# A change to a kernel

A Trainium2 kernel in raw Bass. Each change is traced through the code before it is run; then its result is given, and at the end why.

## The inputs

From the reference program:

~~~python
D_MODEL = 1024
BATCH = 1
SEQ = 128
DEPTH = 1
DEC_BATCH = 1
DEC_SEQ = 1024
PAST_LEN = 128
GRID_W = 64
ML_HEADS = 4
ML_DK = 128
ML_DV = 128
ML_WIDTH = ML_HEADS * ML_DV
HG_HEADS = 4
HG_DK = 128
HG_DV = 128
HG_WIDTH = HG_HEADS * HG_DV
AT_HEADS = 8
AT_KV_HEADS = 2
AT_GROUP = AT_HEADS // AT_KV_HEADS
AT_HD = 64
AT_WIDTH = AT_HEADS * AT_HD
N_BRANCH = 3
BRANCH_W = ML_WIDTH
FFN_HIDDEN = -(-8 * D_MODEL // (3 * 256)) * 256
CHUNK = 64
Q_BLOCK = 128
ROPE_THETA = 10000.0
EPS = 1e-6
IN_SIZES = (ML_HEADS * ML_DK, ML_HEADS * ML_DK, ML_WIDTH, ML_WIDTH, 2 * 2 * ML_HEADS,
            HG_HEADS * HG_DK, 2 * HG_HEADS * HG_DK, HG_WIDTH, HG_WIDTH,
            AT_HEADS * AT_HD, AT_KV_HEADS * AT_HD, AT_KV_HEADS * AT_HD, N_BRANCH * D_MODEL)
IN_COLS = 2 * ML_HEADS * ML_DK + 2 * ML_WIDTH + 4 * ML_HEADS + 3 * HG_HEADS * HG_DK + 2 * HG_WIDTH + (AT_HEADS + 2 * AT_KV_HEADS) * AT_HD + N_BRANCH * D_MODEL
~~~

The reference program's inputs, by name, type and shape:

~~~text
x_prompt: float32 [1, 128, 1024]
x_sample: float32 [1, 1024, 1024]
c: float32 [1, 1024]
cache_k: float32 [1, 1, 128, 2, 64]
cache_v: float32 [1, 1, 128, 2, 64]
state_ml_C: float32 [1, 1, 2, 4, 128, 128]
state_ml_n: float32 [1, 1, 2, 4, 128]
state_ml_m: float32 [1, 1, 2, 4]
state_hg_S: float32 [1, 1, 2, 4, 128, 128]
c_ctx: float32 [1024]
w_ada: float32 [1, 1024, 6144]
b_ada: float32 [1, 6144]
norm1_g: float32 [1, 1024]
norm2_g: float32 [1, 1024]
w_in: float32 [1, 1024, 8464]
ml_gate_b: float32 [1, 2, 2, 4]
ml_norm_g: float32 [1, 512]
hg_lb_logits: float32 [1, 2, 512]
hg_norm_g: float32 [1, 512]
q_norm_g: float32 [1, 64]
k_norm_g: float32 [1, 64]
w_branch: float32 [1, 3, 512, 1024]
w_out: float32 [1, 1024, 1024]
w_ffn_in: float32 [1, 1024, 5632]
w_ffn_out: float32 [1, 2816, 1024]
final_g: float32 [1024]
~~~

## The kernel

This version passes the check below. Parts that the changes do not touch are left out, as marked.

~~~python
from contextlib import ExitStack
import concourse.bass as bass
import numpy as np
from concourse import mybir
F32 = mybir.dt.float32
F32R = mybir.dt.float32r
I32 = mybir.dt.int32
BF16 = mybir.dt.bfloat16
ALU = mybir.AluOpType
ACT = mybir.ActivationFunctionType
AX = mybir.AxisListType
P = 128
D = 1024
KD = D // P
CTX, LAT = 128, 1024
T = CTX + LAT
NT = T // P
TH = T // 3
# ... lines 19 to 24 left out
FFN = 2816
NH = FFN // P
EPS = 1e-6
HALF = 256
UNIT = KD * HALF
NTB = 5
# ... lines 31 to 33 left out
GR = 32 + 4
# ... lines 35 to 37 left out
def three_passes(pe, out, lhs, rhs, first, last):
    for n, (a, b) in enumerate(HL):
        mm = pe.matmul(out, lhs[a], rhs[b], start=first and n == 0, stop=last and n == 2)
    return mm
class Core:
    pass
class Phase:
    def __init__(self, nc, tag):
        self.nc, self.tag, self.stack, self.sems = nc, tag, ExitStack(), []
    def __enter__(self):
        return self
    def __exit__(self, *a):
        self.stack.__exit__(*a)
        self.nc.clear_and_free_semaphores(self.sems)
        self.nc.all_engine_barrier()
    def sb(self, name, shape, dt=F32):
        return self.stack.enter_context(self.nc.sbuf_tensor(f"{self.tag}_{name}", shape, dt))
    def sem(self, name):
        handle = self.nc.alloc_semaphore(f"{self.tag}_{name}")
        self.sems.append(handle)
        return handle
    def block(self):
        return self.stack.enter_context(self.nc.Block())
class Chain:
    def __init__(self, eng, sem):
        self.eng, self.sem, self.n = eng, sem, 0
# ... lines 64 to 79 left out
        mm = pe.matmul(g.ps[r, bank, :], g.sc[:, k, :], w[:, k, :], start=k < 4, stop=k >= KD - 4)
# ... lines 81 to 83 left out
        mm = pe.matmul(cols[:, 8 * b + 2 * t:8 * b + 2 * t + 2], row[:, t * P:t * P + P], g.sel[:], start=True, stop=True)
# ... lines 85 to 87 left out
    bias = g.vcol[:, b0:b0 + 16].unsqueeze(2).broadcast_to([P, 16, 2])
# ... lines 89 to 93 left out
def front(nc, g):
    io, ps = g.io, g.ps
    WL = 2 * P
    WK = WL + 16
    NR = 2
    GROUPS = ((0, 1), (1, 4), (5, 4))
    with Phase(nc, "prj") as ph:
        with nc.sbuf_tensor("prj_xt", [P, NT, D], F32) as xt:
# ... lines 102 to 107 left out
        raw = [ph.sb(f"raw{i}", [P, UNIT]) for i in range(NR)]
        w = [[ph.sb(f"w{n}{i}", [P, KD * 512], F32R) for i in range(2)] for n in ("hi", "lo")]
        stage = ph.sb("tst", [P, 6 * 512])
        tst = [stage[:, 512 * i:512 * i + 512] for i in range(6)]
        junk = stage[:, 1024:2048]
# ... lines 113 to 115 left out
        ss, ms, rstd, half = (ph.sb(n, [P, NT]) for n in ("ss", "ms", "rstd", "half"))
        grow = ph.sb("grow", [98, 512])
        bias, m0 = ph.sb("bias", [GR, 2]), ph.sb("m0", [GR, 1])
# ... lines 119 to 122 left out
        rows_in, pool, squared, rstd_done = ph.sem("rows_in"), ph.sem("pool"), ph.sem("squared"), ph.sem("rstd_done")
        x_in = [ph.sem(f"x_in{i}") for i in range(4)]
# ... lines 125 to 134 left out
        dve, gin, cleared, kept, mg_done = (ph.sem(n) for n in ("dve", "gin", "cleared", "kept", "mg_done"))
# ... lines 136 to 162 left out
        block = ph.block()
        @block.sync
        def _(sp):
            def load(u, src, width):
                if u >= NR:
                    if kinds[u - NR] == "w":
                        sp.wait_ge(lo_done, w_count(u - NR))
                    else:
                        sp.wait_ge(ada_used, a_count(u - NR))
                sp.dma_start(raw[u % NR][:, 0:width], src).then_inc(raw_in[u % NR], 16)
# ... lines 173 to 229 left out
        def _(gp):
            gp.memset(g.ident[:], 0.0).then_inc(pool, 1)
            gp.memset(half[:], -0.5).then_inc(pool, 1)
            gp.wait_ge(pool, 1)
            gp.affine_select(out=g.ident[:], in_=g.ident[:], compare_op=ALU.not_equal, fill=1.0,
                             base=0, pattern=[[-1, P]], channel_multiplier=1).then_inc(ident_done, 1)
            gp.memset(g.sc[:], 0.0).then_inc(sc_clear, 1)
            gp.memset(mg[:], 0.0).then_inc(cleared, 1)
            for n, (t0, nt) in enumerate(GROUPS):
                gp.wait_ge(squared, t0 + nt)
                gp.tensor_scalar(ms[:, t0:t0 + nt], ss[:, t0:t0 + nt], 1.0 / D, EPS, ALU.mult, ALU.add).then_inc(pool, 1)
                gp.wait_ge(pool, 3 + n)
                gp.tensor_tensor(rstd[:, t0:t0 + nt], ms[:, t0:t0 + nt], half[:, t0:t0 + nt], ALU.pow).then_inc(rstd_done, 1)
            gp.wait_ge(turned, 24)
            gp.memset(keep[:], 1.0).then_inc(kept, 1)
            gp.wait_ge(kept, 1)
            gp.memset(keep[0:HEADS, 0:T:P], 0.0).then_inc(kept, 1)
            gp.memset(keep[32:GR, P - 1:T:P], 0.0).then_inc(kept, 1)
# ... lines 248 to 369 left out
            def square(i):
                if i:
                    act.wait_ge(squared, i)
                act.activation(junk, xt[:, i, :], ACT.Square, accum_out=ss[:, i:i + 1]).then_inc(squared, 1)
# ... lines 374 to 571 left out
        self.g, self.first, self.count, self.banks = g, first, count, banks
        self.raw = [ph.sb(f"graw{i}", [P, KD, P]) for i in range(2)]
        self.w = [[ph.sb(f"gw{n}{i}", [P, KD, P], F32R) for i in range(2)] for n in ("hi", "lo")]
# ... lines 575 to 577 left out
        self.hi, self.lo, self.mm, self.ev = (ph.sem(n) for n in ("ghi", "glo", "gmm", "gev"))
        self.at = {"PE": 0, "ACT": 0, "DVE": 0, "SP": 0}
    def _next(self, who, n, most):
        lo = self.at[who]
        self.at[who] = min(lo + n, most)
        return range(lo, self.at[who])
    def load(self, sp, n):
        for j in self._next("SP", n, self.count):
            if j >= 2:
                sp.wait_ge(self.lo, j - 1)
            src = self.g.io["w_bg"][self.first + j].rearrange("p (k n) -> p k n", k=KD)
            sp.dma_start(self.raw[j % 2][:], src).then_inc(self.raw_in[j % 2], 16)
# ... lines 590 to 633 left out
def mlstm(nc, g):
    io, ps = g.io, g.ps
    V1 = DK + 1
    SC, TR, CA, CB, YT, CT = range(6)
    OUT = (4, 0, 4)
    with Phase(nc, "mls") as ph:
# ... lines 640 to 655 left out
        ss, ms, rstd, half = (ph.sb(n, [P, NT]) for n in ("ss", "ms", "rstd", "half"))
# ... lines 657 to 659 left out
        sem = {n: ph.sem(n) for n in ("const", "r6", "wsl", "mol", "mask", "misc", "cols", "dx", "wsx", "qw", "smm", "pw",
                                      "kt", "kw", "cmm", "st", "omm", "dve", "y", "sq", "ss", "ms", "rstd", "yn", "ytm",
                                      "yte", "yout", "cout")}
        gates = Gates(g, ph, 0, 12, (6, 7))
        groups = range(3)
        block = ph.block()
# ... lines 666 to 725 left out
                gp.wait_ge(sem["ms"], h + 1)
                gp.tensor_tensor(rstd[:], ms[:], half[:], ALU.pow).then_inc(sem["rstd"], 1)
# ... lines 728 to 733 left out
                    pe.wait_ge(sem["pw"], 6 * h + 2 * n)
# ... lines 735 to 753 left out
            def out(h, n):
                s = h % 2
                if n == 2:
                    pe.wait_ge(sem["y"], 3 * h + 1)
                for d in range(2):
                    for j in range(3):
                        t = 3 * n + j
                        c = slice(t * P, t * P + P)
                        to = ps[:, OUT[n] + d, j * V1:j * V1 + V1]
                        mm = pe.matmul(to, ub[s][:, d, c], va[s][:, t, :], start=True, stop=t == 0)
                        if t:
                            mm = pe.matmul(to, wsb[:, d, c], st[:, d, t, :], start=False, stop=True)
                    mm.then_inc(sem["omm"], 1)
# ... lines 767 to 787 left out
                pe.wait_ge(sem["pw"], 6 * h + 6)
# ... lines 789 to 839 left out
                        act.wait_ge(sem["ss"], 3 * h + n)
# ... lines 841 to 843 left out
                act.wait_ge(sem["ss"], 3 * h + 3)
                act.activation(ms[:], ss[:], ACT.Copy, bias=EPS, scale=1.0 / DK).then_inc(sem["ms"], 1)
# ... lines 846 to 866 left out
        def _(v):
            link = Chain(v, sem["dve"])
            QS = DK ** -0.5
# ... lines 870 to 877 left out
                                               op0=ALU.mult, op1=ALU.mult).then_inc(sem["pw"], 1)
# ... lines 879 to 934 left out
                        v.wait_ge(sem["ms"], h)
                    v.tensor_reduce(ss[:, three], sq[:], AX.X, ALU.add).then_inc(sem["ss"], 1)
                gates.split(v, 2)
                v.wait_ge(sem["rstd"], h + 1)
# ... lines 939 to 947 left out
def hgrn(nc, g):
    io, ps = g.io, g.ps
    LEVELS = 8
    OUT = (4, 5, 6)
    with Phase(nc, "hgr") as ph:
# ... lines 953 to 964 left out
        ss, ms, rstd, half = (ph.sb(n, [P, NT]) for n in ("ss", "ms", "rstd", "half"))
# ... lines 966 to 968 left out
        sem = {n: ph.sem(n) for n in ("const", "mask", "hfl", "gates", "ini", "lmm", "pc", "upd", "far", "diag", "ktm", "kte",
                                      "smm", "dve", "omm", "sq", "ss", "ms", "rstd", "yn", "ytm", "yte", "yout", "cout", "st")}
        gates = Gates(g, ph, 12, 12, (7,))
        block = ph.block()
# ... lines 973 to 978 left out
            def load(h):
                s = h % 2
                if h >= 2:
                    sp.wait_ge(sem["yout"], 16 * (h - 1))
                tok = lambda c: g.tok_dram[:, h * P + c:h * P + c + P].rearrange("(t p) v -> p t v", p=P)
                for dst, src in ((q[s][:], g.feat_dram[(h + R_HQ) * P:(h + R_HQ) * P + P, :]),
                                 (va[s][:], tok(C_HI)), (hg[s][:], tok(C_HG)),
                                 (s0[s][:, 0, :], io["hg_s0"][0, h * P:h * P + P, :]),
                                 (s0[s][:, 1, :], io["hg_s0"][1, h * P:h * P + P, :]),
                                 (gn[s][:], io["hg_g"][h * P:h * P + P, :])):
                    sp.dma_start(dst, src).then_inc(loaded[s], 16)
# ... lines 990 to 1009 left out
        def _(gp):
            gp.memset(half[:], -0.5).then_inc(sem["const"], 1)
            gp.memset(ad[:], 0.0).then_inc(sem["const"], 1)
            gp.memset(am[:], 0.0).then_inc(sem["const"], 1)
            for h in range(HEADS):
                gp.wait_ge(sem["st"], 6 * h + 6)
                for d in range(2):
                    gp.dma_start(g.outs["hg_s"][d, h * P:h * P + P, :], st[:, d, 0, :]).then_inc(sem["cout"], 16)
                for n in range(3):
                    three = slice(3 * n, 3 * n + 3)
                    gp.wait_ge(sem["ms"], 3 * h + n + 1)
                    gp.tensor_tensor(rstd[:, three], ms[:, three], half[:, three], ALU.pow).then_inc(sem["rstd"], 1)
            gp.wait_ge(sem["cout"], 32 * HEADS)
# ... lines 1023 to 1133 left out
        def _(act):
# ... lines 1135 to 1140 left out
            def work(h):
# ... lines 1142 to 1166 left out
                for n in range(3):
                    for d in range(2):
                        m = 2 * n + d
                        first = 3 * n if d == 0 else 6 - 3 * n
# ... lines 1171 to 1178 left out
                    act.wait_ge(sem["ss"], 3 * h + n + 1)
                    act.activation(ms[:, 3 * n:3 * n + 3], ss[:, 3 * n:3 * n + 3], ACT.Copy, bias=EPS, scale=1.0 / DK
                                   ).then_inc(sem["ms"], 1)
# ... lines 1182 to 1199 left out
        def _(v):
# ... lines 1201 to 1209 left out
            def work(h):
# ... lines 1211 to 1240 left out
                for n in range(3):
                    for d in range(2):
                        m = 2 * n + d
                        first = 3 * n if d == 0 else 6 - 3 * n
# ... lines 1245 to 1271 left out
                        v.wait_ge(sem["ms"], 3 * h - 2 + n)
                    v.tensor_reduce(ss[:, three], sq[:], AX.X, ALU.add).then_inc(sem["ss"], 1)
# ... lines 1274 to 1279 left out
                    v.wait_ge(sem["rstd"], 3 * h + n + 1)
# ... lines 1281 to 1292 left out
def attention(nc, g):
    io, ps = g.io, g.ps
# ... lines 1295 to 1298 left out
    QS = HD ** -0.5
    with Phase(nc, "att") as ph:
# ... lines 1301 to 1304 left out
        kt = [ph.sb(f"kt{n}", [P, KV, NK * P], F32R) for n in ("hi", "lo")]
# ... lines 1306 to 1330 left out
        sem = {n: ph.sem(n) for n in names.split()}
        block = ph.block()
# ... lines 1333 to 1336 left out
        def _(sp):
            tok = lambda c, w: g.tok_dram[:, c:c + w].rearrange("(t p) v -> p t v", p=P)
            with nc.allow_non_contiguous_dma(reason="rows of 64 values"):
                sp.dma_start(kn[:].rearrange("p t h d -> p t (h d)"), tok(C_AK, KV * HD)).then_inc(sem["load"], 16)
# ... lines 1341 to 1364 left out
        def _(gp):
# ... lines 1366 to 1399 left out
        def _(pe):
# ... lines 1401 to 1471 left out
            def group(i, kv, more):
# ... lines 1473 to 1511 left out
        def _(act):
# ... lines 1513 to 1528 left out
            for c in range(AH):
                act.activation(prc[:, c * P:c * P + P], ps[:, 4 + c // G, c % G * P:c % G * P + P], ACT.Exp,
                               bias=mxc[:, c:c + 1], scale=QS).then_inc(sem["cex"], 1)
# ... lines 1532 to 1547 left out
            def group(i, kv, more):
                n = 2 * i + kv
                if more:
                    queries(use(i, 0 if kv == 0 else 3), 1 - kv)
                for j in range(NT):
                    act.wait_ge(sem["s2"], 9 * n + j + 1)
                    act.wait_ge(sem["pv"], 9 * n + j + 1)
                    act.activation(pt[j % 3][:], ps[:, ST + j % 3, :], ACT.Exp, scale=QS).then_inc(sem["ex"], 1)
                    if j == 3 and kv == 0:
                        output(use(i, 1), i)
                if more:
                    shifts(use(i, 2 if kv == 0 else 4), 1 - kv)
# ... lines 1560 to 1569 left out
        def _(v):
# ... lines 1571 to 1573 left out
            v.wait_ge(sem["load"], 64)
# ... lines 1575 to 1692 left out
def blend(nc, g):
    io, ps = g.io, g.ps
    KB, NB = 4, 3
    with Phase(nc, "mrg") as ph:
        ys = [g.ys0[:], g.zb[:, 0:8 * T].rearrange("p (k t) -> p k t", t=T)]
        raw = [g.wraw[:, 2048 * s:2048 * s + 2048] for s in range(2)]
# ... lines 1699 to 1706 left out
        free = g.merged[:].rearrange("p k t -> p (k t)")
        xin, x1, xs, hm = ([free[:, (2 * n + i) * D:(2 * n + i + 1) * D] for i in range(2)] for n in range(4))
        hm = [x.rearrange("p (k n) -> p k n", k=KD) for x in hm]
        junk = free[:, 8 * D:9 * D]
        ss, ms, rstd = (ph.sb(n, [P, NT]) for n in ("ss", "ms", "rstd"))
        half = ph.sb("half", [P, 1])
        y_in = [ph.sem(f"y_in{k}") for k in range(KB)]
        w_in = [ph.sem(f"w_in{i}") for i in range(2)]
        bg_in = [ph.sem(f"bg_in{i}") for i in range(4)]
        wo_in = [ph.sem(f"wo_in{i}") for i in range(4)]
        x_in = [ph.sem(f"x_in{i}") for i in range(2)]
        x_out = [ph.sem(f"x_out{i}") for i in range(2)]
        y_hi, y_lo, w_hi, w_lo, wo_hi, wo_lo = (ph.sem(n) for n in ("y_hi", "y_lo", "w_hi", "w_lo", "wo_hi", "wo_lo"))
        mm_done, taken, bg_sig, summed, m_hi, m_lo = (ph.sem(n) for n in ("mm_done", "taken", "bg_sig", "summed", "m_hi", "m_lo"))
        dve, g_in, o_mm, gated, x1_done, squared = (ph.sem(n) for n in ("dve", "g_in", "o_mm", "gated", "x1_done", "squared"))
        pool, rstd_done, xs_done, turned = (ph.sem(n) for n in ("pool", "rstd_done", "xs_done", "turned"))
        scaled, h_full, h_hi, h_lo = (ph.sem(n) for n in ("scaled", "h_full", "h_hi", "h_lo"))
        ahead, next_hi = ph.sem("ahead"), ph.sem("next_hi")
        block = ph.block()
        @block.sync
        def _(sp):
# ... lines 1728 to 1755 left out
        def _(gp):
            gp.memset(half[:], -0.5).then_inc(pool, 1)
            for n in range(8 * NB):
                if n >= 4:
                    gp.wait_ge(taken, n - 3)
                gp.dma_start(bg[n % 4], g.bg_dram[n * P:n * P + P, :]).then_inc(bg_in[n % 4], 16)
            for i in range(NT):
                gp.wait_ge(squared, i + 1)
                gp.tensor_scalar(ms[:, i:i + 1], ss[:, i:i + 1], 1.0 / D, EPS, ALU.mult, ALU.add).then_inc(pool, 1)
                gp.wait_ge(pool, i + 2)
                gp.tensor_tensor(rstd[:, i:i + 1], ms[:, i:i + 1], half[:], ALU.pow).then_inc(rstd_done, 1)
        @block.scalar
        def _(act):
            def branch_hi(n, k):
                act.wait_ge(y_in[k], 16 * n)
                act.activation(ys[n % 2][:, k, :], ys[n % 2][:, KB + k, :].bitcast(F32), ACT.Copy).then_inc(y_hi, 1)
            def weight_hi(n, s):
                act.wait_ge(w_in[s], 16 * n)
                act.wait_ge(mm_done, 8 * n + 4 * s - 4)
                act.activation(w[0][s], raw[s], ACT.Copy).then_inc(w_hi, 1)
            def out_hi(k):
                act.wait_ge(wo_in[k % 4], 16 * (k // 4) + 16)
                act.wait_ge(mm_done, 16 if k < 4 else 20 if k < 6 else 24)
                act.activation(wo[k][0], quarter[k % 4], ACT.Copy).then_inc(wo_hi, 1)
            def merged_hi(k):
                act.wait_ge(summed, k + 1)
                act.wait_ge(mm_done, 24)
                act.activation(h[0][:, k, :], g.merged[:, k, :], ACT.Copy).then_inc(m_hi, 1)
# ... lines 1784 to 1805 left out
            def square(i):
                act.wait_ge(x1_done, i + 1)
                act.dma_start(g.x1_dram[i * P:i * P + P, :], x1[i % 2]).then_inc(x_out[i % 2], 16)
                if i:
                    act.wait_ge(squared, i)
                act.activation(junk, x1[i % 2], ACT.Square, accum_out=ss[:, i:i + 1]).then_inc(squared, 1)
                act.wait_ge(rstd_done, i + 1)
                if i >= 2:
                    act.wait_ge(turned, i - 1)
                act.activation(xs[i % 2], x1[i % 2], ACT.Copy, scale=rstd[:, i:i + 1]).then_inc(xs_done, 1)
            def split(i):
                act.wait_ge(h_full, i + 1)
                act.activation(h[0][:, :, i * P:i * P + P], hm[i % 2][:], ACT.Copy).then_inc(h_hi, 1)
# ... lines 1819 to 1824 left out
            act.activation(g.wt[:, 0, :], raw[0], ACT.Copy).then_inc(next_hi, 1)
# ... lines 1826 to 1829 left out
        def _(v):
            link = Chain(v, dve)
            def branch_lo(n, k):
                x = ys[n % 2]
                v.wait_ge(y_hi, KB * (n - 1) + k + 1)
                v.tensor_tensor(x[:, KB + k, :], x[:, KB + k, :].bitcast(F32), x[:, k, :].bitcast(F32), ALU.subtract).then_inc(y_lo, 1)
            def weight_lo(n, s):
                v.wait_ge(w_hi, 2 * (n - 1) + s + 1)
                v.tensor_tensor(w[1][s], raw[s], w[0][s].bitcast(F32), ALU.subtract).then_inc(w_lo, 1)
            def out_lo(k):
                v.wait_ge(wo_hi, k + 1)
                v.tensor_tensor(wo[k][1], quarter[k % 4], wo[k][0].bitcast(F32), ALU.subtract).then_inc(wo_lo, 1)
            def merged_lo(k):
                v.wait_ge(m_hi, k + 1)
                if k == 4:
                    v.wait_ge(summed, KD)
                v.tensor_tensor(h[1][:, k, :], g.merged[:, k, :], h[0][:, k, :].bitcast(F32), ALU.subtract).then_inc(m_lo, 1)
            for n in range(NB):
                for t in range(8):
# ... lines 1849 to 1853 left out
                    into = g.merged[:, t, :]
                    dst = part[t % 2] if n else into
# ... lines 1856 to 1860 left out
                    if n == 2:
                        v.tensor_tensor(into, into, part[t % 2], ALU.add).then_inc(summed, 1)
# ... lines 1863 to 1879 left out
            v.wait_ge(g_in, 32)
            v.wait_ge(m_lo, KD)
            def residual(i):
                who = min(i, 1)
                v.wait_ge(o_mm, i + 1)
                if i >= 2:
                    v.wait_ge(x_out[i % 2], 16 * (i // 2))
                    v.wait_ge(xs_done, i - 1)
                v.tensor_tensor(x1[i % 2].rearrange("p (a n) -> p a n", a=2), ps[:, 2 * (i % 2):2 * (i % 2) + 2, :],
                                g1[:, who, :].rearrange("p (a n) -> p a n", a=2), ALU.mult).then_inc(gated, 1)
                v.wait_ge(gated, i + 1)
                v.wait_ge(x_in[i % 2], 16 * (i // 2) + 16)
                v.tensor_tensor(x1[i % 2], x1[i % 2], xin[i % 2], ALU.add).then_inc(x1_done, 1)
            def modulated(i):
                who = min(i, 1)
# ... lines 1895 to 1902 left out
            def split(i):
                v.wait_ge(h_hi, i + 1)
                v.tensor_tensor(h[1][:, :, i * P:i * P + P], hm[i % 2], h[0][:, :, i * P:i * P + P].bitcast(F32),
                                ALU.subtract).then_inc(h_lo, 1)
# ... lines 1907 to 1918 left out
        def _(pe):
            for m in range(8 * NB):
# ... lines 1921 to 1923 left out
                if n and t % 4 == 0:
                    pe.wait_ge(w_lo, 2 * (n - 1) + s + 1)
                if m >= 2:
                    pe.wait_ge(taken, m - 1)
                ws = [x[s].rearrange("p (k n) -> p k n", k=KB) for x in w]
                for c in range(3):
                    for k in range(KB):
                        mm = three_passes(pe, ps[:, 3 * (t % 2) + c, 0:TH], [x[:, k, t % 4 * P:t % 4 * P + P] for x in ws],
                                          [ys[n % 2][:, KB * b + k, c * TH:(c + 1) * TH] for b in range(2)], k == 0, k == KB - 1)
# ... lines 1933 to 1942 left out
            for i in range(NT):
                if i >= 2:
                    pe.wait_ge(gated, i - 1)
                for k in range(KD):
                    if i == 0:
                        pe.wait_ge(m_lo, k + 1)
                        pe.wait_ge(wo_lo, k + 1)
                    for n in range(2):
                        mm = three_passes(pe, ps[:, 2 * (i % 2) + n, :], [x[:, k, i * P:i * P + P] for x in h],
                                          [x[:, 512 * n:512 * n + 512] for x in wo[k]], k == 0, k == KD - 1)
                mm.then_inc(o_mm, 1)
                if i:
                    turn(i - 1)
            turn(NT - 1)
# ... lines 1957 to 2101 stand in the diff
                            u = 3 * n + (2, 5, 7).index(k)
                            out(j - 1, 1 - s, range(u, u + 1))
            step(0, 0, first=True)
# ... lines 2105 to 2174 stand in the diff
    with ExitStack() as stack:
        g = Core()
        g.io, g.outs = io, outs
        dram = lambda name, shape: nc.dram_tensor(name, shape, F32).ap()
        g.gate_rows = dram("gate_rows", [2, 2 * D])
        g.tok_dram = dram("tok_dram", [T, TW])
        g.feat_dram = dram("feat_dram", [NFQ * HALF, T])
        g.bg_dram = dram("bg_dram", [NBG * HALF, T])
# ... lines 2183 to 2185 left out
        g.x1_dram = dram("x1_dram", [T, D])
        sb = lambda n, s, d=F32: stack.enter_context(nc.sbuf_tensor(n, s, d))
        g.ps = stack.enter_context(nc.psum_tensor("ps", [P, 8, 512], F32))
# ... lines 2189 to 2194 left out
        def operand(hs, name):
            return [hs.enter_context(nc.sbuf_tensor(f"{name}_{n}", [P, KD, T], F32R)) for n in ("hi", "lo")]
        with ExitStack() as hs:
            with nc.sbuf_tensor("hx", [P, 2 * KD * T], F32) as g.hx:
                pass
            g.h = operand(hs, "h")
            front(nc, g)
            mlstm(nc, g)
            hgrn(nc, g)
# ... lines 2204 to 2211 stand in the diff
            pass
        g.xb = sb("xb", [P, KD, T], F32R)
        with nc.sbuf_tensor("zf", [P, 6 * D + 5 * T], F32) as g.zf:
            pass
        g.zb = sb("zb", [P, 6 * D + 5 * T], F32R)
        blend(nc, g)
# ... lines 2218 to 2224 stand in the diff
                                .reshape(n // width, P, k // P * width))
def lay_out(i):
    w_in = np.asarray(i["w_in"])[0]
    o = {}
    at = {}
    pos = 0
    for name, n in (("mq", 512), ("mk", 512), ("mv", 512), ("mo", 512), ("mg", 16), ("hq", 512), ("hf", 1024),
                    ("hi", 512), ("hg", 512), ("aq", 512), ("ak", 128), ("av", 128), ("bg", 3072)):
        at[name] = w_in[:, pos:pos + n]
        pos += n
    aq = at["aq"].reshape(D, KV, AH // KV, HD).transpose(0, 2, 1, 3).reshape(D, AH * HD)
    tok = np.concatenate([at["mv"], at["mo"], at["hi"], at["hg"], aq], axis=1)
    wt = tok.reshape(2, 4, P, NTB, 512).transpose(3, 0, 2, 1, 4).reshape(2 * NTB, P, UNIT)
    last = np.concatenate([at["ak"], at["av"], at["mg"]], axis=1)
    feat = np.concatenate([at["mq"], at["mk"], at["hq"], at["hf"]], axis=1)
    o["w_tok"] = np.ascontiguousarray(wt)
    o["w_tok_last"] = units(last, TLAST)[0]
    o["w_feat"] = units(feat, HALF)
    o["w_bg"] = units(at["bg"], P)
    wa = np.asarray(i["w_ada"])[0].reshape(D, 6, D)
    wa = np.concatenate([wa[:, 0:2], wa[:, 3:5], wa[:, 2:3], wa[:, 5:6]], axis=1).reshape(D, 6 * D)
# ... lines 2246 to 2289 left out
def kernel(**inputs):
# ... lines 2291 to 2294 left out
    io = {name[3:]: nc.dram_tensor(name, a.shape, mybir.dt.from_np(a.dtype), kind="ExternalInput").ap()
          for name, a in arrays.items()}
    outs = {name: nc.dram_tensor(f"out_{name}", shape, F32, kind="ExternalOutput").ap() for name, shape in OUTS}
    build(nc, io, outs)
    r = run_bass_kernel_spmd(nc, [arrays], core_ids=[0]).results[0]
    y_prompt, y_sample, k, v, ml_s, ml_m, hg_s = (np.asarray(r[f"out_{name}"]) for name, _ in OUTS)
# ... lines 2301 to 2305 left out
~~~

## The check

Each version is built for the chip and then run in the instruction-level simulator with its race detector on. The run must end, and the outputs must be finite and agree with the reference within bounds. A version can fail by a data race, a semaphore race, a deadlock, NaN or inf, wrong values, a read of memory that it has not written, or a refusal by the build. The simulator fills memory that was never written with NaN and refuses most reads of bytes that still belong to an earlier tile.

## Change 1, to the kernel above

~~~diff
--- before.py
+++ after.py
@@ -1957,145 +1957,253 @@
 def ffn(nc, g):
     io, ps = g.io, g.ps
     with Phase(nc, "ffn") as ph:
-        raw = [g.wraw[:, UNIT * i:UNIT * i + UNIT] for i in range(2)]
+        raw, raw1 = g.wraw[:, 0:UNIT], g.wraw[:, UNIT:2 * UNIT]
         w = [[g.wt[:, 2 * n + i, :].rearrange("p (k n) -> p k n", k=KD) for i in range(2)] for n in range(2)]
         ow = [[g.zb[:, (2 * n + i) * D:(2 * n + i + 1) * D] for i in range(2)] for n in range(2)]
-        oraw = [g.zf[:, at:at + D] for at in (5 * D + 5 * T, 4 * D)]
+        oraw, g2 = g.zf[:, 5 * D + 5 * T:6 * D + 5 * T], g.zf[:, 4 * D:5 * D]
         gate = g.zf[:, 5 * D:5 * D + T]
         a = [[g.zb[:, 5 * D + (2 * n + i + 1) * T:5 * D + (2 * n + i + 2) * T] for i in range(2)] for n in range(2)]
-        w_in = [ph.sem(f"w_in{i}") for i in range(2)]
-        o_in = [ph.sem(f"o_in{i}") for i in range(2)]
-        w_hi, w_lo, o_hi, o_lo = (ph.sem(n) for n in ("w_hi", "w_lo", "o_hi", "o_lo"))
-        gu_mm = ph.sem("gu_mm")
-        silu = ph.sem("silu")
-        prod = ph.sem("prod")
-        a_hi, a_lo = ph.sem("a_hi"), ph.sem("a_lo")
-        out_mm = ph.sem("out_mm")
-        added = ph.sem("added")
-        cleared = ph.sem("cleared")
+        pw = [g.wrawr[:, UNIT + n * D:UNIT + n * D + D] for n in range(2)]
+        pw_last = [g.wt[:, 2 * n, 0:D] for n in range(2)]
+        fg, g2p = g.wraw[:, 0:D], g.wraw[:, D:2 * D]
+        xp, junk = g.wtf[:, 0, D:2 * D], g.wtf[:, 2, D:2 * D]
+        ss, ms, rstd = (ph.sb(n, [P, NT]) for n in ("ss", "ms", "rstd"))
+        half = ph.sb("half", [P, 1])
+        pool, mean_done = ph.sem("pool"), ph.sem("mean_done")
+        w_in, o_in = ph.sem("w_in"), ph.sem("o_in")
+        w_hi, w_lo, p_hi, p_lo, o_gated, o_hi, o_lo = (ph.sem(n) for n in ("w_hi", "w_lo", "p_hi", "p_lo", "o_gated", "o_hi", "o_lo"))
+        gu_mm, silu, prod, a_hi, a_lo = (ph.sem(n) for n in ("gu_mm", "silu", "prod", "a_hi", "a_lo"))
+        out_mm, added, cleared, x1_in, g2_in, last_in = (ph.sem(n) for n in ("out_mm", "added", "cleared", "x1_in", "g2_in", "last_in"))
+        prompt, squared, rstd_done, y_done, y_out = (ph.sem(n) for n in ("prompt", "squared", "rstd_done", "y_done", "y_out"))
         GATE, UP, OUT = 0, 3, 6
+        L, LS = NH - 1, 1
+        LATE = (0, 3, 1, 4)
         block = ph.block()
         @block.sync
         def _(sp):
-            def load(j, s, wait=True):
-                if wait:
-                    sp.wait_ge(w_lo, j - 1)
-                sp.dma_start(raw[s], io["w_ffn_in"][bass.ds(j, 1)].rearrange("a p n -> (a p) n")).then_inc(w_in[s], 16)
-                if wait:
-                    sp.wait_ge(o_lo, j - 1)
-                sp.dma_start(oraw[s], io["w_ffn_out"][bass.ds(j * P, P), :]).then_inc(o_in[s], 16)
-            for s in range(2):
-                sp.sem_inc(w_in[s], 16)
-            sp.sem_inc(o_in[0], 16)
-            sp.dma_start(oraw[1], io["w_ffn_out"][P:2 * P, :]).then_inc(o_in[1], 16)
-            with sp.Fori(0, NH // 2 - 1) as i:
-                for s in range(2):
-                    load(2 * i + s + 2, s)
+            def load(j):
+                sp.wait_ge(w_lo, j)
+                sp.dma_start(raw, io["w_ffn_in"][bass.ds(j, 1)].rearrange("a p n -> (a p) n")).then_inc(w_in, 16)
+            def load_out(j):
+                sp.wait_ge(o_lo, j)
+                sp.dma_start(oraw, io["w_ffn_out"][bass.ds(j * P, P), :]).then_inc(o_in, 16)
+            sp.sem_inc(w_in, 32)
+            sp.sem_inc(o_in, 16)
+            sp.dma_start(g2, g.gate_rows[1, D:2 * D].partition_broadcast(P)).then_inc(g2_in, 16)
+            for i in range(0, LAT // P, 4):
+                sp.dma_start(g.acc[:, 1 + i:5 + i, :],
+                             g.x1_dram[P + i * P:P + (i + 4) * P, :].rearrange("(t p) d -> p t d", p=P)).then_inc(x1_in, 16)
+            with sp.Fori(0, NH - 2) as i:
+                load(i + 2)
+                load_out(i + 1)
+            sp.wait_ge(o_lo, L)
+            sp.dma_start(oraw, io["w_ffn_out"][L * P:L * P + P, :]).then_inc(o_in, 16)
+            sp.wait_ge(w_lo, NH)
+            sp.dma_start(g2p, g.gate_rows[0, D:2 * D].partition_broadcast(P)).then_inc(last_in, 16)
+            sp.dma_start(fg, io["final_g"].partition_broadcast(P)).then_inc(last_in, 16)
+            sp.wait_ge(gu_mm, 6 * L)
+            sp.dma_start(xp, g.x1_dram[0:P, :]).then_inc(last_in, 16)
+            for i in range(NT):
+                sp.wait_ge(y_done, i + 1)
+                dst = g.outs["y_sample"][i * P - P:i * P, :] if i else g.outs["y_prompt"]
+                sp.dma_start(dst, g.acc[:, i, :]).then_inc(y_out, 16)
+            sp.wait_ge(y_out, 16 * NT)
         @block.gpsimd
         def _(gp):
-            gp.memset(g.acc, 0.0).then_inc(cleared, 1)
-        def times(j, s):
-            return 8 * j + 16 - 8 * s
+            gp.memset(g.acc[:, 0, :], 0.0).then_inc(cleared, 1)
+            gp.memset(half[:], -0.5).then_inc(pool, 1)
+            gp.wait_ge(pool, 1)
+            for i in range(NT):
+                gp.wait_ge(mean_done, i + 1)
+                gp.tensor_tensor(rstd[:, i:i + 1], ms[:, i:i + 1], half[:], ALU.pow).then_inc(rstd_done, 1)
         @block.scalar
         def _(act):
             act.sem_inc(silu, 3)
-            def w_split(j, s, wait=True):
-                act.wait_ge(w_in[s], times(j, s))
-                if wait:
+            def w_split(j, s, first=False):
+                act.wait_ge(w_in, 16 * j + 16)
+                if not first:
                     act.wait_ge(gu_mm, 6 * j - 6)
-                act.activation(w[0][s].rearrange("p k n -> p (k n)"), raw[s], ACT.Copy).then_inc(w_hi, 1)
-            def step(j, s, first=False, last=False):
-                if not last:
-                    w_split(j + 1, 1 - s, not first)
+                act.activation(w[0][s].rearrange("p k n -> p (k n)"), raw1 if first else raw, ACT.Copy).then_inc(w_hi, 1)
+            def gated(j, t, n, first=False):
+                act.wait_ge(gu_mm, 6 * j + n + 1)
+                if not first:
+                    act.wait_ge(a_lo, 3 * j + t - 2)
+                act.activation(gate[:, t * TH:t * TH + TH], ps[:, GATE + t, 0:TH], ACT.Silu).then_inc(silu, 1)
+            def a_split(j, s, t):
+                act.wait_ge(prod, 3 * j + t + 4)
+                act.activation(a[0][s][:, t * TH:t * TH + TH], gate[:, t * TH:t * TH + TH], ACT.Copy).then_inc(a_hi, 1)
+            def prompt_hi(j, s, into, first=False):
+                act.wait_ge(o_in, 16 * j + 16)
+                if first:
+                    act.wait_ge(w_lo, 2)
+                else:
+                    act.wait_ge(out_mm, 18 * j - 16)
+                act.activation(into, oraw, ACT.Copy).then_inc(p_hi, 1)
+            def out_hi(j, s, first=False):
+                act.wait_ge(o_gated, j + 1)
+                if not first:
+                    act.wait_ge(added, 18 * j - 16)
+                act.activation(ow[0][s], oraw, ACT.Copy).then_inc(o_hi, 1)
+            def step(j, s, first=False):
+                w_split(j + 1, 1 - s, first)
                 for t in range(3):
-                    act.wait_ge(gu_mm, 6 * j + t + 1)
-                    if not first:
-                        act.wait_ge(a_lo, 3 * j + t - 2)
-                    act.activation(gate[:, t * TH:t * TH + TH], ps[:, GATE + t, 0:TH], ACT.Silu).then_inc(silu, 1)
+                    gated(j, t, t, first)
                     if t == 0:
-                        act.wait_ge(o_in[s], times(j, s))
-                        if not first:
-                            act.wait_ge(added, 18 * j - 16)
-                        act.activation(ow[0][s], oraw[s], ACT.Copy).then_inc(o_hi, 1)
+                        prompt_hi(j, s, pw[0], first)
+                    if t == 1:
+                        out_hi(j, s, first)
                 for t in range(3):
-                    act.wait_ge(prod, 3 * j + t + 4)
-                    act.activation(a[0][s][:, t * TH:t * TH + TH], gate[:, t * TH:t * TH + TH], ACT.Copy).then_inc(a_hi, 1)
+                    a_split(j, s, t)
             act.sem_inc(w_hi, 1)
             step(0, 0, first=True)
             with act.Fori(0, NH // 2 - 1) as i:
                 for s in range(2):
                     step(2 * i + 1 + s, 1 - s)
-            step(NH - 1, 1, last=True)
+            act.wait_ge(gu_mm, 6 * L)
+            act.wait_ge(o_in, 16 * NH)
+            act.activation(pw_last[0], oraw, ACT.Copy).then_inc(p_hi, 1)
+            out_hi(L, LS)
+            for t in range(3):
+                gated(L, t, 2 * t)
+                a_split(L, LS, t)
+            for i in range(NT):
+                if i:
+                    act.wait_ge(added, 18 * L + 2 * i + 4)
+                else:
+                    act.wait_ge(prompt, 4)
+                act.activation(junk, g.acc[:, i, :], ACT.Square, scale=1.0 / 32.0, accum_out=ss[:, i:i + 1]).then_inc(squared, 1)
+                act.wait_ge(squared, i + 1)
+                act.activation(ms[:, i:i + 1], ss[:, i:i + 1], ACT.Copy, bias=EPS).then_inc(mean_done, 1)
         @block.vector
         def _(v):
             v.sem_inc(prod, 3)
             v.sem_inc(added, 2)
-            def w_split(j, s):
+            def w_split(j, s, first=False):
                 v.wait_ge(w_hi, j + 1)
-                v.tensor_tensor(w[1][s].rearrange("p k n -> p (k n)"), raw[s],
+                v.tensor_tensor(w[1][s].rearrange("p k n -> p (k n)"), raw1 if first else raw,
                                 w[0][s].rearrange("p k n -> p (k n)").bitcast(F32), ALU.subtract).then_inc(w_lo, 1)
-            def add(j, us):
+            def add(n, u, bank):
+                dst = g.acc[:, u // 2, u % 2 * 512:u % 2 * 512 + 512]
+                v.wait_ge(out_mm, n + u + 1)
+                v.tensor_tensor(dst, dst, ps[:, bank, :], ALU.add).then_inc(added, 1)
+            def adds(j, us):
                 for u in us:
-                    dst = g.acc[:, u // 2, u % 2 * 512:u % 2 * 512 + 512]
-                    v.wait_ge(out_mm, 18 * j + u + 1)
-                    v.tensor_tensor(dst, dst, ps[:, OUT + u % 2, :], ALU.add).then_inc(added, 1)
-            def times_up(j, t):
+                    add(18 * j, u, OUT + u % 2)
+            def prompt_lo(j, s, hi, lo):
+                v.wait_ge(p_hi, j + 1)
+                v.tensor_tensor(lo, oraw, hi.bitcast(F32), ALU.subtract).then_inc(p_lo, 1)
+                v.wait_ge(p_lo, j + 1)
+                v.tensor_tensor(oraw, oraw, g2, ALU.mult).then_inc(o_gated, 1)
+            def out_lo(j, s):
+                v.wait_ge(o_hi, j + 1)
+                v.tensor_tensor(ow[1][s], oraw, ow[0][s].bitcast(F32), ALU.subtract).then_inc(o_lo, 1)
+            def times_up(j, t, n):
                 r = slice(t * TH, t * TH + TH)
-                v.wait_ge(gu_mm, 6 * j + t + 4)
+                v.wait_ge(gu_mm, 6 * j + n + 1)
                 v.wait_ge(silu, 3 * j + t + 4)
                 v.tensor_tensor(gate[:, r], gate[:, r], ps[:, UP + t, 0:TH], ALU.mult).then_inc(prod, 1)
             def a_split(j, s, t):
                 r = slice(t * TH, t * TH + TH)
                 v.wait_ge(a_hi, 3 * j + t + 1)
                 v.tensor_tensor(a[1][s][:, r], gate[:, r], a[0][s][:, r].bitcast(F32), ALU.subtract).then_inc(a_lo, 1)
-            def step(j, s, first=False, last=False):
+            def step(j, s, first=False):
                 if not first:
-                    add(j - 1, range(0, 3))
-                if not last:
-                    w_split(j + 1, 1 - s)
+                    adds(j - 1, range(0, 3))
+                w_split(j + 1, 1 - s, first)
                 if not first:
-                    add(j - 1, range(3, 6))
-                v.wait_ge(o_hi, j + 1)
-                v.tensor_tensor(ow[1][s], oraw[s], ow[0][s].bitcast(F32), ALU.subtract).then_inc(o_lo, 1)
+                    adds(j - 1, range(3, 6))
+                prompt_lo(j, s, pw[0], pw[1])
                 if not first:
-                    add(j - 1, range(6, 9))
+                    adds(j - 1, range(6, 9))
+                out_lo(j, s)
                 for t in range(3):
                     u = 9 + 3 * t
                     if not first:
-                        add(j - 1, range(u, u + 2))
-                    times_up(j, t)
+                        adds(j - 1, range(u, u + 2))
+                    times_up(j, t, 3 + t)
                     if not first:
-                        add(j - 1, range(u + 2, u + 3))
+                        adds(j - 1, range(u + 2, u + 3))
                     a_split(j, s, t)
             v.sem_inc(w_lo, 1)
+            v.wait_ge(g2_in, 16)
+            step(0, 0, first=True)
             v.wait_ge(cleared, 1)
-            step(0, 0, first=True)
+            v.wait_ge(x1_in, 32)
             with v.Fori(0, NH // 2 - 1) as i:
                 for s in range(2):
                     step(2 * i + 1 + s, 1 - s)
-            step(NH - 1, 1, last=True)
-            add(NH - 1, range(18))
+            def last_add(u):
+                add(18 * L, u, OUT + u % 2 if u < 9 else LATE[(u - 9) % 4])
+            def residual():
+                v.wait_ge(last_in, 48)
+                v.wait_ge(added, 18 * L + 4)
+                v.tensor_tensor(g.acc[:, 0, :], g.acc[:, 0, :], g2p, ALU.mult).then_inc(prompt, 2)
+                v.wait_ge(prompt, 2)
+                v.tensor_tensor(g.acc[:, 0, :], g.acc[:, 0, :], xp, ALU.add).then_inc(prompt, 2)
+            def norm(i):
+                v.wait_ge(rstd_done, i + 1)
+                v.scalar_tensor_tensor(out=g.acc[:, i, :], in0=g.acc[:, i, :], scalar=rstd[:, i:i + 1], in1=fg,
+                                       op0=ALU.mult, op1=ALU.mult).then_inc(y_done, 1)
+            prompt_lo(L, LS, pw_last[0], pw_last[1])
+            out_lo(L, LS)
+            times_up(L, 0, 1)
+            a_split(L, LS, 0)
+            last_add(0)
+            last_add(1)
+            residual()
+            last_add(2)
+            times_up(L, 1, 3)
+            a_split(L, LS, 1)
+            last_add(3)
+            last_add(4)
+            norm(0)
+            last_add(5)
+            last_add(6)
+            last_add(7)
+            norm(1)
+            last_add(8)
+            times_up(L, 2, 5)
+            a_split(L, LS, 2)
+            last_add(9)
+            norm(2)
+            last_add(10)
+            last_add(11)
+            norm(3)
+            last_add(12)
+            last_add(13)
+            norm(4)
+            last_add(14)
+            last_add(15)
+            norm(5)
+            last_add(16)
+            last_add(17)
+            for i in (6, 7, 8):
+                norm(i)
         @block.tensor
         def _(pe):
             def out(j, s, us):
                 for u in us:
                     tile = u // 2
                     if u == 0:
+                        pe.wait_ge(p_lo, j + 1)
+                    if u == 2:
                         pe.wait_ge(o_lo, j + 1)
                     if u % 6 == 0:
                         pe.wait_ge(a_lo, 3 * j + u // 6 + 1)
                     pe.wait_ge(added, 18 * j + u + 1)
+                    ws = [pw[0], pw[1]] if u < 2 else [x[s] for x in ow]
                     three_passes(pe, ps[:, OUT + u % 2, :], [x[s][:, tile * P:tile * P + P] for x in a],
-                                 [x[s][:, u % 2 * 512:u % 2 * 512 + 512] for x in ow], True, True).then_inc(out_mm, 1)
+                                 [x[:, u % 2 * 512:u % 2 * 512 + 512] for x in ws], True, True).then_inc(out_mm, 1)
+            def group(j, s, up, t, k):
+                return three_passes(pe, ps[:, (UP if up else GATE) + t, 0:TH], [x[s][:, k, up * P:up * P + P] for x in w],
+                                    [x[:, k, t * TH:t * TH + TH] for x in g.h], k == 0, k == KD - 1)
             def step(j, s, first=False):
                 pe.wait_ge(w_lo, j + 1)
                 for n in range(6):
                     t = n % 3
                     pe.wait_ge(silu if n < 3 else prod, 3 * j + t + 1)
                     for k in range(KD):
-                        mm = three_passes(pe, ps[:, (GATE if n < 3 else UP) + t, 0:TH],
-                                          [x[s][:, k, n // 3 * P:n // 3 * P + P] for x in w],
-                                          [x[:, k, t * TH:t * TH + TH] for x in g.h], k == 0, k == KD - 1)
+                        mm = group(j, s, n // 3, t, k)
                         if k == KD - 1:
                             mm.then_inc(gu_mm, 1)
                         if k in (2, 5, 7) and not first:
@@ -2105,70 +2213,38 @@
             with pe.Fori(0, NH // 2 - 1) as i:
                 for s in range(2):
                     step(2 * i + 1 + s, 1 - s)
-            step(NH - 1, 1)
-            out(NH - 1, 1, range(18))
-def finish(nc, g):
-    io = g.io
-    with Phase(nc, "fin") as ph:
-        x1 = g.yf
-        free = g.xf[:].rearrange("p k t -> p (k t)")
-        g2, fg = free[:, 0:2 * D].rearrange("p (a n) -> p a n", a=2), free[:, 2 * D:3 * D]
-        out = [free[:, (3 + i) * D:(4 + i) * D] for i in range(3)]
-        junk = free[:, 6 * D:7 * D]
-        ss, ms, rstd = (ph.sb(n, [P, NT]) for n in ("ss", "ms", "rstd"))
-        half = ph.sb("half", [P, 1])
-        g_in, x_in, y_out = ph.sem("g_in"), [ph.sem(f"x_in{i}") for i in range(3)], ph.sem("y_out")
-        gated, summed, squared, pool, rstd_done, y_done = (ph.sem(n) for n in ("gated", "summed", "squared", "pool",
-                                                                             "rstd_done", "y_done"))
-        y_outs = [ph.sem(f"y_out{i}") for i in range(3)]
-        block = ph.block()
-        @block.sync
-        def _(sp):
-            for who in range(2):
-                sp.dma_start(g2[:, who, :], g.gate_rows[who, D:2 * D].partition_broadcast(P)).then_inc(g_in, 16)
-            for n in range(3):
-                sp.dma_start(x1[:, 3 * n:3 * n + 3, :],
-                             g.x1_dram[3 * n * P:3 * (n + 1) * P, :].rearrange("(t p) d -> p t d", p=P)).then_inc(x_in[n], 16)
-            sp.dma_start(fg, io["final_g"].partition_broadcast(P)).then_inc(g_in, 16)
-            for i in range(NT):
-                sp.wait_ge(y_done, i + 1)
-                dst = g.outs["y_sample"][i * P - P:i * P, :] if i else g.outs["y_prompt"]
-                sp.dma_start(dst, out[i % 3]).then_inc(y_outs[i % 3], 16)
-            for s in y_outs:
-                sp.wait_ge(s, 48)
-        @block.gpsimd
-        def _(gp):
-            gp.memset(half[:], -0.5).then_inc(pool, 1)
-            for i in range(NT):
-                gp.wait_ge(squared, i + 1)
-                gp.tensor_scalar(ms[:, i:i + 1], ss[:, i:i + 1], 1.0 / D, EPS, ALU.mult, ALU.add).then_inc(pool, 1)
-                gp.wait_ge(pool, i + 2)
-                gp.tensor_tensor(rstd[:, i:i + 1], ms[:, i:i + 1], half[:], ALU.pow).then_inc(rstd_done, 1)
-        @block.scalar
-        def _(act):
-            for i in range(NT):
-                act.wait_ge(summed, i + 1)
-                if i:
-                    act.wait_ge(squared, i)
-                act.activation(junk, x1[:, i, :], ACT.Square, accum_out=ss[:, i:i + 1]).then_inc(squared, 1)
-        @block.vector
-        def _(v):
-            def total(i):
-                v.tensor_tensor(g.acc[:, i, :], g.acc[:, i, :], g2[:, min(i, 1), :], ALU.mult).then_inc(gated, 1)
-                v.wait_ge(x_in[i // 3], 16)
-                v.wait_ge(gated, i + 1)
-                v.tensor_tensor(x1[:, i, :], x1[:, i, :], g.acc[:, i, :], ALU.add).then_inc(summed, 1)
-            v.wait_ge(g_in, 48)
-            total(0)
-            total(1)
-            for i in range(NT):
-                if i + 2 < NT:
-                    total(i + 2)
-                v.wait_ge(rstd_done, i + 1)
-                if i >= 3:
-                    v.wait_ge(y_outs[i % 3], 16 * (i // 3))
-                v.scalar_tensor_tensor(out=out[i % 3], in0=x1[:, i, :], scalar=rstd[:, i:i + 1], in1=fg,
-                                       op0=ALU.mult, op1=ALU.mult).then_inc(y_done, 1)
+            def last_out(u):
+                tile, n = u // 2, slice(u % 2 * 512, u % 2 * 512 + 512)
+                if u == 0:
+                    pe.wait_ge(p_lo, NH)
+                    pe.wait_ge(o_lo, NH)
+                if u % 6 == 0:
+                    pe.wait_ge(a_lo, 3 * L + u // 6 + 1)
+                if u < 9:
+                    bank = OUT + u % 2
+                    pe.wait_ge(added, 18 * L + u + 1)
+                else:
+                    bank = LATE[(u - 9) % 4]
+                    if u >= 13:
+                        pe.wait_ge(added, 18 * L + u - 1)
+                for j in (L - 1, L):
+                    s = j % 2
+                    ws = [x[s] for x in ow] if u >= 2 else pw if j < L else pw_last
+                    mm = three_passes(pe, ps[:, bank, :], [x[s][:, tile * P:tile * P + P] for x in a],
+                                      [x[:, n] for x in ws], j < L, j == L)
+                mm.then_inc(out_mm, 1)
+            pe.wait_ge(w_lo, NH)
+            for n in range(6):
+                up, t = n % 2, n // 2
+                pe.wait_ge(prod if up else silu, 3 * L + t + 1)
+                for k in range(KD):
+                    mm = group(L, LS, up, t, k)
+                    if k == KD - 1:
+                        mm.then_inc(gu_mm, 1)
+                    if n >= 3 and k in (2, 5, 7):
+                        last_out(3 * (n - 3) + (2, 5, 7).index(k))
+            for u in range(9, 18):
+                last_out(u)
 OUTS = [("y_prompt", [CTX, D]), ("y_sample", [LAT, D]), ("k", [CTX, KV * HD]), ("v", [CTX, KV * HD]),
         ("ml_s", [2, HEADS * P, DK + 1]), ("ml_m", [HEADS, 2]), ("hg_s", [2, HEADS * P, DK])]
 def build(nc, io, outs):
@@ -2204,8 +2280,12 @@
         with nc.sbuf_tensor("yf", [P, NT, D], F32) as g.yf:
             pass
         g.ys0 = sb("ys0", [P, KD, T], F32R)
+        with nc.sbuf_tensor("wtf", [P, 4, UNIT], F32) as g.wtf:
+            pass
         g.wt = sb("wt", [P, 4, UNIT], F32R)
-        g.wraw = sb("wraw", [P, 2 * UNIT])
+        with nc.sbuf_tensor("wraw", [P, 2 * UNIT], F32) as g.wraw:
+            pass
+        g.wrawr = sb("wrawr", [P, 2 * UNIT], F32R)
         attention(nc, g)
         g.merged = sb("merged", [P, KD, T])
         with nc.sbuf_tensor("xf", [P, KD, T], F32) as g.xf:
@@ -2218,7 +2298,6 @@
         g.h = [g.ys0, g.xb]
         g.acc = g.merged[:].rearrange("p k t -> p (k t)").rearrange("p (t d) -> p t d", d=D)
         ffn(nc, g)
-        finish(nc, g)
 def units(a, width):
     k, n = a.shape
     return np.ascontiguousarray(a.reshape(k // P, P, n // width, width).transpose(2, 1, 0, 3)
~~~

### Trace

1. The diff, in order.
 - Buffers: `raw` becomes one half of `wraw`, and `raw1` is the other half. `oraw` becomes one buffer. `g2` takes the old second `oraw`.
 - New views: `pw` over `raw1`; `pw_last`, `xp` and `junk` over weight slot 0; `fg` and `g2p` over `raw`.
 - SP: single `w_in` and `o_in`; x1 goes straight into `g.acc` tiles 1..8; output DMAs move here from `finish`.
 - Pool: clears only tile 0, then computes `rstd`.
 - ACT: adds `prompt_hi`, splits after `o_gated`, peels unit L, adds squares and means.
 - DVE: adds `prompt_lo` with gating in place, a peeled tail, `residual` and `norm`.
 - PE: `u < 2` uses `pw`; the tail `last_out` folds units L-1 and L into one PSUM group, on banks 6, 7 and then `LATE`.
 - `build`: aliases `wtf`/`wt` and `wraw`/`wrawr`; `finish` is removed.

2. Geometry: NH = 2816/128 = 22, so L = 21 and LS = 1. UNIT = 2048 = 2·D, so `pw[0]`, `pw[1]` exactly fill the `raw1` half. In `zf`, `g2` is 4D..5D, `gate` 5D..5D+T, `a` runs to 5D+5T, and `oraw` is the last D. None overlap. The alias pairs have equal shapes and add only the two weight views over existing bytes.

3. Is a weight load early? `sem_inc(w_in, 32)` covers units 0 and 1. `load(2)` waits `w_lo >= 2`, met by `v.sem_inc(w_lo, 1)` plus the split of unit 1. A middle one, `load(11)`, waits 11, when unit 10 is split out of `raw`. The last is `load(21)`, total 32 + 20·16 = 352, and ACT asks 16·21+16 = 352. Only one load is in flight at a time, which satisfies the full-multiple-of-16 rule in the Trainium skill's DMA page.

4. Does `pw` overwrite unit 1 too soon? `prompt_hi(first)` waits `w_lo >= 2`, after the DVE has read `raw1`; that wait implies ACT's own read finished. For j = 10 it waits `out_mm >= 164` = 18·9 + 2, so both prompt halves of unit 9 are done. Closed.

5. Is `oraw` safe when gated in place? `prompt_lo` waits `p_hi`, subtracts, waits `p_lo`, multiplies by `g2`, and raises `o_gated`; `out_hi` waits that and `out_lo` waits `o_hi`. Refill waits `o_lo`. `o_in` ends at 16 + 21·16 = 352, and unit 21 asks 352. `g2_in >= 16` precedes the first multiply. Closed.

6. Accumulator start: the memset covers tile 0, and two DMAs of four tiles each give `x1_in` 32. The DVE waits `cleared` and 32 before the first `adds`, in step 1. Every byte is written first.

7. Can the steady loop stall at a middle trip, j = 10? PE group 0 emits outs 0..2 of unit 9. Out 0 needs `added >= 163` = 2 + 161, so all but one of the 162 adds of units 0..8. Outs 6 and 7 need adds through 5, which DVE issues before `prompt_lo`. `prompt_lo` needs ACT after `gated(10,0)`, which needs PE group 0 and `a_lo >= 28`, from unit 9. `out_hi` follows `gated(10,1)`, before group 2's product is needed. Outs 9 and 10 need adds through 8, which end before `out_lo`. No cycle.

8. Counts at the end of the loop. PE runs `step(0)` with no outs, then `pe.Fori(0, NH // 2 - 1)`, ten trips of two: j = 1..20, each with `out(j - 1, ...)`. Units 0..19 give `out_mm` = 20·18 = 360. On the DVE, `adds(j - 1, ...)` in the same twenty steps gives `added` = 2 + 360 = 362.

9. The old code then ran `step(NH - 1, 1)`, which emitted the 18 outs of unit 20, and a further 18 for unit 21. The new tail emits 18 groups for both units together: `for j in (L - 1, L)` with `start` only on L-1, then `mm.then_inc(out_mm, 1)` once. Do the tail waits allow for the 18 missing increments?
 - `last_out(0)`: `pe.wait_ge(added, 18 * L + u + 1)` = 379. The semaphore holds 362.
 - `last_add(0)`: `add(18 * L, u, ...)` waits `out_mm >= 18*21 + 0 + 1` = 379. It holds 360, and even all 18 last outs would reach only 378.
 Does any line add 18? The added-side increments are `v.sem_inc(added, 2)` and the one in `add`; `out_mm` is raised by `out` and `last_out` only. Nothing else on any engine touches them.

10. Following the machine to that point: PE waits `w_lo >= 22` (met), runs groups n = 0, 1, 2 and most of n = 3. Group 3, k = 2, calls `last_out(0)`. ACT's `out_hi(L)` waits `added >= 18*21-16` = 362, which is met, so `o_lo` reaches 22; `a_lo >= 64` is met by unit 21's t = 0 split. The `added >= 379` wait then never passes. DVE passes `a_split(L, LS, 0)` and stops in `last_add(0)` on `out_mm >= 379`. ACT stops at `gu_mm >= 6L+3` or, after group 2, at `prod >= 3L+5`, because DVE never reaches `times_up(L, 1, 3)`. SP stops at `y_done >= 1`. Every engine with work left is blocked.

11. Remaining places. `xp` waits `gu_mm >= 126`, so slot 0 is free of unit 20; `pw_last[0]` waits the same; `fg` and `g2p` wait `w_lo >= 22`. `last_in` is awaited at its full 48. In `LATE`, bank 0 is read by the SiLU and bank 3 by `times_up(L, 0)`, both before `a_lo` for t = 0; banks 1 and 4 are likewise finished before the third split that u = 12 needs. `scalar_tensor_tensor` has SBUF operands starting at partition 0. These raise no earlier fault.

12. Weighing: all loop-time accesses examined are ordered, and the operands look legal. The first certain failure is the mismatch of 18 in both `added` and `out_mm`, met on every schedule on entry to the fused tail. The forecast is a hang with PE and DVE waiting for 379.

Verdict before the run: it deadlocks (chance of passing: 4 in 100).

### Result

The version deadlocked.

~~~text
DeadlockException: Deadlock detected!
simulate(): machine quiescent with 52 timeline(s) still parked — deadlock:
  core 0 I-14819: parked on SemWait { wait: SyncWait { sync_type: semaphore, id: 125, ant_name: Some("ffn_y_done"), wait_mode: sem_ge_imm, wait_value: Some(1), wait_reg: None }, receive_overhead_ns: 0 }
  core 0 I-14843: parked on SemWait { wait: SyncWait { sync_type: semaphore, id: 101, ant_name: Some("ffn_mean_done"), wait_mode: sem_ge_imm, wait_value: Some(1), wait_reg: None }, receive_overhead_ns: 35 }
  core 0 I-15027: parked on SemWait { wait: SyncWait { sync_type: semaphore, id: 113, ant_name: Some("ffn_prod"), wait_mode: sem_ge_imm, wait_value: Some(68), wait_reg: None }, receive_overhead_ns: 8 }
[cut]
~~~

## Trying a fix

Steps 9 and 10 found it: `prod >= 68` is ACT's t = 1 split, behind DVE and PE waiting for 379; SP and ACT's other lines wait for 1. The tail needs base 18 * (L - 1). Separately, `norm(0)` and `norm(1)` precede the `times_up(L, 2, 5)` that ACT's squares need.

~~~diff
--- before.py
+++ after.py
@@ -2069,5 +2069,5 @@
             for i in range(NT):
                 if i:
-                    act.wait_ge(added, 18 * L + 2 * i + 4)
+                    act.wait_ge(added, 18 * (L - 1) + 2 * i + 4)
                 else:
                     act.wait_ge(prompt, 4)
@@ -2134,8 +2134,8 @@
                     step(2 * i + 1 + s, 1 - s)
             def last_add(u):
-                add(18 * L, u, OUT + u % 2 if u < 9 else LATE[(u - 9) % 4])
+                add(18 * (L - 1), u, OUT + u % 2 if u < 9 else LATE[(u - 9) % 4])
             def residual():
                 v.wait_ge(last_in, 48)
-                v.wait_ge(added, 18 * L + 4)
+                v.wait_ge(added, 18 * (L - 1) + 4)
                 v.tensor_tensor(g.acc[:, 0, :], g.acc[:, 0, :], g2p, ALU.mult).then_inc(prompt, 2)
                 v.wait_ge(prompt, 2)
@@ -2157,12 +2157,12 @@
             last_add(3)
             last_add(4)
-            norm(0)
             last_add(5)
             last_add(6)
             last_add(7)
-            norm(1)
             last_add(8)
             times_up(L, 2, 5)
             a_split(L, LS, 2)
+            norm(0)
+            norm(1)
             last_add(9)
             norm(2)
@@ -2223,9 +2223,9 @@
                 if u < 9:
                     bank = OUT + u % 2
-                    pe.wait_ge(added, 18 * L + u + 1)
+                    pe.wait_ge(added, 18 * (L - 1) + u + 1)
                 else:
                     bank = LATE[(u - 9) % 4]
                     if u >= 13:
-                        pe.wait_ge(added, 18 * L + u - 1)
+                        pe.wait_ge(added, 18 * (L - 1) + u - 1)
                 for j in (L - 1, L):
                     s = j % 2
~~~

With base 360, `last_out(0)` needs 361 of 362 and `last_add(0)` needs 361, its own group; bank reuse at u = 13 waits for 372, adds 0 to 9. ACT squares tiles only after its third split, so both early norms now follow `a_split(L, LS, 2)`. `out_hi(L)` rightly keeps 362. The remaining risk is a race or a wrong value in the fused tail, which never ran; every wait examined there covers its data. Chance of passing: 86 in 100.

The patched version passed the check.

The run confirms base 360 and that both early norms may follow the third split; it tests neither alone, and not on a chip. The patch cures both faults. It gives up the place that the change gave `norm(0)` and `norm(1)`, ahead of `times_up(L, 2, 5)`. By the code, moving ACT's first two squares ahead of its third split would keep that place and also break the cycle. The cause's "SP and ACT's other lines wait for 1" is false: `mean_done` 1 is Pool's wait.

## Why change 1 failed

The deciding rule comes from the code: a wait never passes if the increments that can come without it do not reach its count. `out_mm` could reach only 378 in all. `added` could reach 380, but every add past 362 needs an out that PE issues behind its own wait for 379. Before the change each unit had its own 18 increments, so `18 * j` was the true base for every unit, the last included. The old norm ran in a phase of its own, after every product.

The second rule concerns order within an engine: a wait placed ahead of work that its producer needs closes a cycle. DVE waits for `rstd_done` 1, which comes through Pool from ACT's first square. ACT is then still waiting for `prod` 69 from `times_up(L, 2, 5)`, which stood later on DVE. By the code, a repair of the counts alone would still hang; it was not run.

A chip would hang too; the Trainium skill's page on debugging hangs names unsatisfiable semaphore waits.

The trace in hindsight. The forecast of a deadlock was right. Step 9 decided it, and its 379, 360, 362 and 378 recount correctly.

Step 10, "ACT stops at `gu_mm >= 6L+3` or": group 2 brings `gu_mm` to 129, so that wait passes, and only the one on `prod` holds. The same step's "most of n = 3" is false too: `last_out(0)` is called at k = 2, so only three of the eight k steps of that group have been issued when PE parks.

Step 11, "banks 1 and 4 are likewise finished before the third split that u = 12 needs": bank 1 is first rewritten at u = 11. The guard is u = 6's wait for `a_lo` 65.

The trace missed the cycle between the early norms and ACT's squares; the patched version lacks it. Steps 3 to 7 found no stall in the loop, and ACT's arrival at unit 21 supports that.

To carry over. When a peeled tail merges two iterations into one set of increments, recount every wait in the tail from the real semaphore totals. Then check that each engine's order of tail work does not put a wait ahead of what the other engine needs to satisfy it.
